# A change to a kernel

A Trainium2 kernel in raw Bass. Each change is traced through the code before it is run; then its result is given, and at the end why.

## The inputs

From the reference program:

~~~python
D_MODEL = 1024
BATCH = 1
SEQ = 2048
DEPTH = 2
DEC_BATCH = 1
DEC_SEQ = 32
PAST_LEN = 512
CHUNK = 64
EPS = 1e-6
H_A = 4
DK_A = 64
DV_A = 128
GATE_RANK_A = 16
GATE_NORM_A = 16.0
W_A = H_A * DV_A
H_B = 8
KVH_B = 2
G_B = H_B // KVH_B
HD_B = 64
W_B = H_B * HD_B
WINDOW = 128
WINDOW_CHUNKS = WINDOW // CHUNK
N_BUCKETS = 32
MAX_DISTANCE = 128
D_INNER_C = 2 * D_MODEL
P_C = 64
H_C = D_INNER_C // P_C
G_C = 4
HPG_C = H_C // G_C
N_C = 128
CONV_W = 4
CONV_DIM = D_INNER_C + 2 * G_C * N_C
N_AB = (DEPTH + 1) // 2
N_CL = DEPTH // 2
SPLIT_AB = (H_A * DK_A, H_A * DK_A, W_A, GATE_RANK_A, W_A, W_B, KVH_B * HD_B, KVH_B * HD_B, W_B)
D_IN_AB = 2 * H_A * DK_A + 2 * W_A + GATE_RANK_A + 2 * W_B + 2 * KVH_B * HD_B
SPLIT_C = (D_INNER_C, CONV_DIM, H_C)
D_IN_C = D_INNER_C + CONV_DIM + H_C
kernel_name = 'hybrid_gla_swa_ssd_stream_step'
F32 = jnp.float32
_drawn_inputs = setup_inputs
def setup_inputs(seed: int = 0) -> dict:
    key = jax.random.key(seed)
    ks = jax.random.split(key, 32)
    def nrm(i, shape, scale):
        return jax.random.normal(ks[i], shape, F32) * scale
    win_rows = min(WINDOW, PAST_LEN)
    dt0 = jnp.exp(jax.random.uniform(ks[20], (N_CL, H_C), F32) * (math.log(0.1) - math.log(0.001)) + math.log(0.001))
    dt_bias = dt0 + jnp.log(-jnp.expm1(-dt0))
    return {
        'x_prompt': nrm(0, (BATCH, SEQ, D_MODEL), 1.0),
        'x_sample': nrm(1, (DEC_BATCH, DEC_SEQ, D_MODEL), 1.0),
        'cache_swa_k': nrm(2, (N_AB, DEC_BATCH, win_rows, KVH_B, HD_B), 1.0),
        'cache_swa_v': nrm(3, (N_AB, DEC_BATCH, win_rows, KVH_B, HD_B), 1.0),
        'state_gla': nrm(4, (N_AB, DEC_BATCH, H_A, DK_A, DV_A), 0.5),
        'state_ssd': nrm(5, (N_CL, DEC_BATCH, H_C, P_C, N_C), 0.5),
        'state_conv': nrm(6, (N_CL, DEC_BATCH, CONV_W - 1, CONV_DIM), 1.0),
        'rms_g': 1.0 + nrm(7, (DEPTH, D_MODEL), 0.02),
        'w_in_ab': nrm(8, (N_AB, D_MODEL, D_IN_AB), D_MODEL ** -0.5),
        'w_gate_up_a': nrm(9, (N_AB, GATE_RANK_A, H_A * DK_A), GATE_RANK_A ** -0.5),
        'b_gate_a': nrm(10, (N_AB, H_A * DK_A), 0.1),
        'g_out_a': 1.0 + nrm(11, (N_AB, DV_A), 0.02),
        'g_q_b': 1.0 + nrm(12, (N_AB, HD_B), 0.02),
        'g_k_b': 1.0 + nrm(13, (N_AB, HD_B), 0.02),
        'sink_b': nrm(14, (N_AB, H_B), 0.5),
        'rel_bias': nrm(15, (N_BUCKETS, H_B), 0.5),
        'w_out_ab': nrm(16, (N_AB, W_A + W_B, D_MODEL), (W_A + W_B) ** -0.5),
        'w_in_c': nrm(17, (N_CL, D_MODEL, D_IN_C), D_MODEL ** -0.5),
        'conv_w_c': nrm(18, (N_CL, CONV_W, CONV_DIM), CONV_W ** -0.5),
        'conv_b_c': nrm(19, (N_CL, CONV_DIM), 0.02),
        'dt_bias_c': dt_bias,
        'a_log_c': jnp.log(jax.random.uniform(ks[21], (N_CL, H_C), F32, 1.0, 16.0)),
        'd_skip_c': 1.0 + nrm(22, (N_CL, H_C), 0.1),
        'g_y_c': 1.0 + nrm(23, (N_CL, D_INNER_C), 0.02),
        'w_out_c': nrm(24, (N_CL, D_INNER_C, D_MODEL), D_INNER_C ** -0.5),
    }
def setup_inputs(seed=0):
    import zlib
    import numpy as np
    out = dict(_drawn_inputs(seed))
    spreads = {}
    factors = {'g_out_a': 4.422, 'g_q_b': 8.0, 'g_k_b': 2.836, 'sink_b': 8.0, 'g_y_c': 4.055}
    for name, (base, spread) in spreads.items():
        noise = np.random.default_rng([zlib.crc32(name.encode()), seed]).standard_normal(out[name].shape)
        drawn = base * np.exp(spread * noise) if base else spread * noise
        out[name] = jnp.asarray(drawn.astype(out[name].dtype))
    for name, factor in factors.items():
        out[name] = (out[name] * factor).astype(out[name].dtype)
    return out
~~~

## The kernel

This version passes the check below. Parts that the changes do not touch are left out, as marked.

~~~python
from contextlib import ExitStack
import numpy as np
import concourse.bass as bass
from concourse import mybir
ALU = mybir.AluOpType
ACT = mybir.ActivationFunctionType
AX = mybir.AxisListType
F32 = mybir.dt.float32
U32 = mybir.dt.uint32
F32R = mybir.dt.float32r
P = 128
DM = 1024
KT = DM // P
SEQ, DEC = 2048, 32
NT = 1 + SEQ // P
EPS = 1e-6
HA, DK, DV, RANK = 4, 64, 128, 16
HB, KVH, HD = 8, 2, 64
NBUCK, WIN = 32, 128
GC, HPG, PC, NC, HC = 4, 8, 64, 128, 32
DI = 2048
GW = DI // GC
# ... lines 23 to 70 left out
def bc(ap, n):
    a, b = ap.shape
    return ap.unsqueeze(2).to_broadcast([a, b, n])
def two_views(nc, stack, raw, low, shape):
    with ExitStack() as first:
        r = first.enter_context(nc.sbuf_tensor(raw, shape, F32))
    return r, stack.enter_context(nc.sbuf_tensor(low, shape, F32R))
# ... lines 78 to 90 left out
def program(nc, a, o):
    ctx = ExitStack()
    with ctx:
        psum = [ctx.enter_context(nc.psum_tensor(f"bank{i}", [P, 512], F32)) for i in range(8)]
        def sb(name, shape, stack=ctx):
            return stack.enter_context(nc.sbuf_tensor(name, shape, F32))
        c = {}
        c["ident"] = sb("ident", [P, P])
# ... lines 99 to 142 left out
def setup(nc, a, c, d, w, psum):
    with ExitStack() as ctx:
        def sb(name, shape):
            return ctx.enter_context(nc.sbuf_tensor(name, shape, F32))
# ... lines 147 to 229 left out
                nc.tensor.transpose(psum[k][:, 0:n], src[:, :], c["ident"][0:n, 0:n]).then_inc(s["cols_full"], 1)
    return s
class Tile:
    def __init__(self, t, odd=0):
        self.t, self.fixed = t, isinstance(t, int)
        self.buf = (t if self.fixed else odd) % 2
        self.sample = self.fixed and t == 0
        self.R = DEC if self.sample else P
        self.nth2 = t + 2 - self.buf
# ... lines 239 to 248 left out
def since(eng, sem, x, back, n=1):
    if not x.fixed or x.t >= back:
        eng.wait_ge(sem, n * (x.t - back + 1))
def layer_gla(nc, a, o, c, d, w, psum):
    with ExitStack() as ctx:
        def sb(name, shape, dtype=F32):
            return ctx.enter_context(nc.sbuf_tensor(name, shape, dtype))
# ... lines 256 to 276 left out
        oh, ol = sb("oa_high", [P, 4, P], F32R), sb("oa_low", [P, 4, P], F32R)
# ... lines 278 to 481 left out
        def _(dve):
# ... lines 483 to 563 left out
            def variance_o(x):
                R = x.R
                dve.wait_ge(s["o_sq"], x.t + 1)
                V.tensor_scalar(st[0:R, 12:16], st[0:R, 8:12], 1.0 / DV, EPS, ALU.mult, ALU.add).then_inc(s["o_var"], 1)
            def gated(x):
# ... lines 569 to 573 left out
                z3 = zt[0:R, :].rearrange("p (h v) -> p h v", h=HA)
# ... lines 575 to 613 left out
        def _(pe):
            M, T = nc.tensor.matmul, nc.tensor.transpose
# ... lines 616 to 656 left out
            def gate_low(x):
                pe.wait_ge(s["vg_copied"], x.t + 1)
                since(pe, s["b_scal"], x, 1)
                T(B_G[0:RANK, 0:x.R], vg[x.buf][0:x.R, 512 + 256:512 + A_VG], c["ident"][0:x.R, 0:x.R]).then_inc(s["glt_full"], 1)
# ... lines 661 to 728 left out
def layer_swa(nc, a, o, c, d, w, psum):
    with ExitStack() as ctx:
        def sb(name, shape, dtype=F32):
            return ctx.enter_context(nc.sbuf_tensor(name, shape, dtype))
# ... lines 733 to 739 left out
        oh, ol = sb("oT_high", [P, KT, P], F32R), sb("oT_low", [P, KT, P], F32R)
# ... lines 741 to 746 left out
        zb = [sb(f"zb{i}", [P, HB * HD]) for i in range(2)]
        qn = sb("qn", [P, HB * HD])
        qT = sb("qT", [P, HB // 2, P])
        sqk = sb("sqk", [P, P])
        kdup = sb("kdup", [P, KVH, 2, HD])
        kz = sb("kz", [P, KVH, 2, 2 * P])
        vcur = sb("vcur", [P, KVH * HD])
        vprev = sb("vprev", [P, KVH * HD])
        sc = sb("sc", [P, HB, 2 * P])
        pT = sb("pT", [P, 2, 4, P])
        st = sb("st_b", [P, 64])
        st2 = sb("st2", [P, 64])
        st3 = sb("st3", [P, 32])
        dtw = sb("dtw", [HC, 3, P])
        dtac = sb("dtac", [HC, 2, P])
# ... lines 762 to 779 stand in the diff
            wo = a["w_out_ab"][0].rearrange("(k p) n -> k p n", p=P)
            def weights(k):
                sp.wait_ge(s["w_low"], k + 1)
# ... lines 783 to 799 left out
            def store_x1(x):
                sp.wait_ge(s["x1_made"], x.t + 1)
                sp.dma_start(d["x1"][x.t][0:x.R, :], x1[0:x.R, :]).then_inc(s["x1_out"], 16)
            def store_h1(x):
                t, R = x.t, x.R
                sp.wait_ge(s["h2_half"], 2 * t + 2)
                for dst, src in ((d["h1h"], h1h), (d["h1l"], h1l)):
                    sp.dma_start(dst[t].rearrange("p (k r) -> p k r", k=KT)[:, :, 0:R], src[:, :, 0:R].bitcast(F32)).then_inc(s["hT_out"], 16)
            def store_dt(x):
# ... lines 809 to 811 left out
                sp.wait_ge(s["dtok_made"], t + 1)
                sp.dma_start(d["dtok"][t][0:R, :], dtok[0:R, :]).then_inc(s["dt_out"], 16)
            def start(x, n):
# ... lines 815 to 818 left out
                sp.dma_start(vprev[:, :], a["cache_swa_v"][0, 0].rearrange("r k e -> r (k e)")).then_inc(s["kcache_in"], 16)
# ... lines 820 to 833 left out
                sp.dma_start(o["swa_v_sample"][0, 0].rearrange("r k e -> r (k e)"), vcur[0:DEC, :]).then_inc(s["fin_out"], 16)
# ... lines 835 to 862 left out
            sp.dma_start(o["swa_v_prompt"][0, 0].rearrange("r k e -> r (k e)"), vcur[:, :]).then_inc(s["fin_out"], 16)
# ... lines 864 to 868 left out
        def _(pool):
            nc.gpsimd.memset(kz[:, :, :, :], 0.0).then_inc(s["init0"], 1)
            nc.gpsimd.memset(vcur[:, :], 0.0).then_inc(s["init0"], 1)
            pool.wait_ge(s["bias_in"], 32)
            nc.gpsimd.tensor_tensor(bias[:, :, :], bias[:, :, :],
                                    band.unsqueeze(1).to_broadcast([P, HB, 2 * P]), ALU.add).then_inc(s["bias_made"], 1)
# ... lines 875 to 878 left out
            def shift(t):
# ... lines 880 to 886 left out
                pool.wait_ge(s["pv_full"], 2 * t + 2)
                pool.sem_inc(s["pool_step"], 1)
                nc.gpsimd.tensor_copy(vprev[:, :], vcur[:, :]).then_inc(s["kv_shifted"], 1)
# ... lines 890 to 893 left out
        def _(act):
            A = nc.scalar.activation
            cq, cp, cn, cdt = (Chain(act, y) for y in (s["act_q"], s["act_p"], s["act_n"], s["act_dt"]))
            def weights_high(k):
                if k < KT:
                    act.wait_ge(c["wb_in"][k], 32)
                    A(wh[:, k, :], raw[:, k, :], ACT.Copy, scale=c["vec"][:, V_RMS0 + k:V_RMS0 + k + 1]).then_inc(s["w_high"], 1)
                else:
                    act.wait_ge(wo_in[k - KT], 16)
                    A(vh[:, k - KT, :], raw[:, k - KT, :], ACT.Copy).then_inc(s["w_high"], 1)
            def softmax(x, half):
# ... lines 905 to 908 left out
                for h in range(4 * half, 4 * half + 4):
                    ins = A(sc[0:R, h, 0:nk], sc[0:R, h, 0:nk], ACT.Exp, bias=st2[0:R, 8 + h:9 + h],
# ... lines 911 to 916 left out
            def weights_turned(x, half):
                R = x.R
                act.wait_ge(s["pt_full"], 2 * x.t + half + 1)
                if half == 0:
                    since(act, s["pv_full"], x, 1, 2)
                else:
# ... lines 923 to 932 stand in the diff
                for k in range(KT):
                    A(xh[:, k, :], xr[:, k, :], ACT.Copy, scale=c["vec"][:, V_RMS1 + k:V_RMS1 + k + 1]).then_inc(c["x_high"], 1)
            def x1_squares(x):
                R = x.R
                cn.tile(x.t)
                act.wait_ge(s["x1_made"], x.t + 1)
                since(act, s["dt_full"], x, 1)
                since(act, s["h2_half"], x, 1, 2)
                A(xn[0:R, :], x1[0:R, :], ACT.Square, accum_out=st2[0:R, 48:49]).then_inc(s["x1_sq"], 1)
                act.wait_ge(s["x1_var"], x.t + 1)
                cn(A(st2[0:R, 50:51], st2[0:R, 49:50], ACT.Ln))
                A(st2[0:R, 51:52], st2[0:R, 50:51], ACT.Exp, scale=-0.5).then_inc(s["x1_ln"], 1)
            def x1_normed(x):
                R = x.R
                act.wait_ge(s["x1_rstd"], x.t + 1)
                A(xn[0:R, :], x1[0:R, :], ACT.Copy, scale=st2[0:R, 53:54]).then_inc(s["xn2_made"], 1)
            def x1_high(x):
                since(act, s["hT_out"], x, 1, 32)
# ... lines 951 to 960 stand in the diff
                act.wait_ge(s["dt_full"], t + 1)
                A(dtw[:, 0, 0:R], B_DT[0:HC, 0:R], ACT.Abs, bias=c["dtb"][:, 0:1]).then_inc(s["dt_abs"], 1)
                act.wait_ge(s["dt_abs"], t + 1)
                cdt(A(dtw[:, 1, 0:R], dtw[:, 0, 0:R], ACT.Exp, scale=-1.0))
                A(dtw[:, 1, 0:R], dtw[:, 1, 0:R], ACT.Ln, bias=1.0).then_inc(s["dt_ln"], 1)
            def squares(x):
# ... lines 967 to 972 left out
                A(qn[0:R, :], B_QB[0:R, :], ACT.Square).then_inc(s["qb_sq"], 1)
                act.wait_ge(s["qb_var"], t + 1)
                cq(A(st[0:R, 34:44], st[0:R, 24:34], ACT.Ln))
                A(st[0:R, 44:54], st[0:R, 34:44], ACT.Exp, scale=-0.5).then_inc(s["qb_ln"], 1)
# ... lines 977 to 983 stand in the diff
                R = x.R
                since(act, s["kv_shifted"], x, 1, 2)
                if not x.sample:
                    act.wait_ge(s["fin_out"], 32)
                A(vcur[0:R, :], kvin[0:R, P:2 * P], ACT.Copy).then_inc(s["v_copied"], 1)
                act.wait_ge(s["ktr_full"], x.t + 1)
                kp = B_KT[:, 0:KVH * P].rearrange("p (j r) -> p j r", j=KVH)
                A(kz[0:HD, :, 0, P:P + R], kp[0:HD, :, 0:R], ACT.Copy)
                A(kz[HD:P, :, 1, P:P + R], kp[HD:P, :, 0:R], ACT.Copy).then_inc(s["kz_made"], 1)
            def start(x, n):
# ... lines 994 to 999 left out
                A(kz[HD:P, :, 1, 0:P], B_KT[HD:P, 0:KVH * P].rearrange("p (j r) -> p j r", j=KVH), ACT.Copy).then_inc(s["kcache_kept"], 1)
# ... lines 1001 to 1005 left out
            def step(x, n, m):
                first = x.fixed and x.t == 0
                before = None if first else Tile(x.t - 1, 1 - x.buf)
# ... lines 1009 to 1012 left out
                    x1_normed(before)
                softmax(x, 1)
# ... lines 1015 to 1026 stand in the diff
                softmax(x, 0)
# ... lines 1028 to 1038 stand in the diff
                quarters(x)
                x1_high(x)
                time_step(x)
            tiles(start, step, end, act)
        @block.vector
        def _(dve):
            V = nc.vector
            cq, ck, cm, cd, cn, cdt = (Chain(dve, y) for y in (
# ... lines 1047 to 1058 left out
            def scores(x):
# ... lines 1060 to 1069 left out
                for b in range(4):
                    dve.wait_ge(s["sc_full"], 4 * t + 2 * (b // 2) + 2)
                    h = 4 * (b // 2) + b % 2
                    V.tensor_tensor(sc[0:R, h:h + 3:2, 0:nk],
                                    B_SC[b][0:R, :].rearrange("p (f k) -> p f k", f=2)[:, :, 0:nk],
                                    bias[0:R, h:h + 3:2, 0:nk], ALU.add).then_inc(s["sc_added"], 1)
                dve.wait_ge(s["sc_added"], 4 * t + 4)
                cm(V.tensor_reduce(st3[0:R, 16:24], sc[0:R, :, 0:nk], AX.X, ALU.max))
                cm(V.tensor_tensor(st3[0:R, 16:24], st3[0:R, 16:24], c["sink"][0:R, :], ALU.max))
                V.tensor_tensor(st2[0:R, 32:40], c["sink"][0:R, :], st3[0:R, 16:24], ALU.subtract)
                V.tensor_scalar(st2[0:R, 8:16], st3[0:R, 16:24], -1.0, None, ALU.mult).then_inc(s["mx_made"], 1)
            def window_sums(x):
                R = x.R
                cd.tile(x.t)
                dve.wait_ge(s["p_made"], 2 * x.t + 2)
                cd(V.tensor_tensor(st3[0:R, 24:32], st2[0:R, 16:24], st2[0:R, 24:32], ALU.add))
# ... lines 1086 to 1092 stand in the diff
                if half == 0:
                    since(dve, s["pv_full"], x, 1, 2)
                else:
# ... lines 1096 to 1110 stand in the diff
                    dve.wait_ge(c["x_high"], k + 1)
                    V.scalar_tensor_tensor(xl[:, k, :], xr[:, k, :], c["vec"][:, V_RMS1 + k:V_RMS1 + k + 1],
                                           xh[:, k, :].bitcast(F32), ALU.mult, ALU.subtract).then_inc(c["x_low"], 1)
            def residual(x):
                R = x.R
                dve.wait_ge(s["x1_in"], 16 * x.t + 16)
                for n in range(2):
                    dve.wait_ge(s["out_full"], 2 * x.t + n + 1)
                    ins = V.tensor_tensor(x1[0:R, 512 * n:512 * n + 512], x1[0:R, 512 * n:512 * n + 512],
                                          B_OUT[n][0:R, :], ALU.add)
                ins.then_inc(s["x1_made"], 1)
            def variance_x1(x):
                R = x.R
                dve.wait_ge(s["x1_sq"], x.t + 1)
                V.tensor_scalar(st2[0:R, 49:50], st2[0:R, 48:49], 1.0 / DM, EPS, ALU.mult, ALU.add).then_inc(s["x1_var"], 1)
            def norm_x1(x):
                R = x.R
                cn.tile(x.t)
                dve.wait_ge(s["x1_ln"], x.t + 1)
                newton(cn, st2[0:R, 51:52], st2[0:R, 49:50], st2[0:R, 52:53], st2[0:R, 53:54]).then_inc(s["x1_rstd"], 1)
            def turned_x1(x):
                t, R = x.t, x.R
                for k in range(2):
                    if k == 0:
                        since(dve, s["h2_half"], x, 1, 2)
                    dve.wait_ge(s["h2_full"], 2 * t + k + 1)
                    V.tensor_copy(h1T[:, 4 * k:4 * k + 4, 0:R],
                                  B_H2[k][:, :].rearrange("p (k r) -> p k r", k=4)[:, :, 0:R]).then_inc(s["h2_copied"], 1)
            def x1_low(x):
                t, R = x.t, x.R
                since(dve, s["hT_out"], x, 1, 32)
                for k in range(2):
                    dve.wait_ge(s["h2_high"], 2 * t + k + 1)
                    V.tensor_tensor(h1l[:, 4 * k:4 * k + 4, 0:R], h1T[:, 4 * k:4 * k + 4, 0:R],
                                    h1h[:, 4 * k:4 * k + 4, 0:R].bitcast(F32), ALU.subtract).then_inc(s["h2_half"], 1)
            def time_step(x):
                t, R = x.t, x.R
                cdt.tile(t)
                dve.wait_ge(s["dt_abs"], t + 1)
                cdt(V.tensor_scalar(dtw[:, 2, 0:R], B_DT[0:HC, 0:R], c["dtb"][:, 0:1], 0.0, ALU.add, ALU.max))
                dve.wait_ge(s["dt_ln"], t + 1)
                since(dve, s["dt_out"], x, 1, 32)
                cdt(V.tensor_tensor(dtac[:, 0, 0:R], dtw[:, 2, 0:R], dtw[:, 1, 0:R], ALU.add))
                cdt(V.tensor_scalar(dtw[:, 2, 0:R], dtac[:, 0, 0:R], c["acol"][:, 0:1], None, ALU.mult))
                V.tensor_tensor_scan(dtac[:, 1, 0:R], c["ones"][0:HC, 0:R], dtw[:, 2, 0:R], 0.0, ALU.mult, ALU.add).then_inc(s["dtac_made"], 1)
            def time_step_tok(x):
                R = x.R
                dve.wait_ge(s["dttr_full"], x.t + 1)
                V.tensor_copy(dtok[0:R, :].rearrange("p (g e h) -> p e g h", g=GC, e=2),
                              B_DTT[0:R, P:P + 2 * HC].rearrange("p (e g h) -> p e g h", e=2, g=GC)).then_inc(s["dtok_made"], 1)
            def variances(x):
# ... lines 1162 to 1168 left out
                V.tensor_scalar(st[0:R, 32:34], st2[0:R, 40:42], 1.0 / HD, EPS, ALU.mult, ALU.add).then_inc(s["qb_var"], 1)
            def window_in(x):
# ... lines 1171 to 1174 left out
                V.tensor_tensor(qn[0:R, :].rearrange("p (h e) -> p h e", h=HB),
                                B_QB[0:R, :].rearrange("p (h e) -> p h e", h=HB),
                                bc(st3[0:R, 0:8], HD), ALU.mult).then_inc(s["qn_made"], 1)
# ... lines 1178 to 1188 left out
            def window_gate(x):
                R = x.R
                dve.wait_ge(s["zb_tanh"], x.t + 1)
                zt = zb[x.buf][0:R, :]
                V.scalar_tensor_tensor(zt, zt, 1.0, B_ZB[0:R, :], ALU.add, ALU.mult).then_inc(s["zb_made"], 1)
            def queries_turned(x):
                dve.wait_ge(s["qtr_full"], x.t + 1)
                since(dve, s["sc_full"], x, 1, 4)
                V.tensor_scalar(qT[:, :, 0:x.R], B_QT[:, :].rearrange("p (k r) -> p k r", k=4)[:, :, 0:x.R],
                                c["vec"][:, V_GQ:V_GQ + 1], None, ALU.mult).then_inc(s["qT_made"], 1)
            def start(x, n):
                V.tensor_reduce(fold[:, :], c["ident"][:, :].rearrange("p (j h) -> p h j", h=HC), AX.X, ALU.add).then_inc(s["fold_made"], 1)
# ... lines 1201 to 1208 left out
            def step(x, n, m):
                first = x.fixed and x.t == 0
                before = None if first else Tile(x.t - 1, 1 - x.buf)
# ... lines 1212 to 1218 left out
                window_sums(x)
                weights_turned(x, 0)
                variances(n)
# ... lines 1222 to 1235 stand in the diff
                scores(x)
                variance_x1(before)
                norm_x1(before)
                window_sums(x)
# ... lines 1240 to 1251 stand in the diff
                norm_x1(x)
                turned_x1(x)
                x1_low(x)
                time_step(x)
# ... lines 1256 to 1258 left out
        def _(pe):
            M, T = nc.tensor.matmul, nc.tensor.transpose
# ... lines 1261 to 1269 left out
            def queries(x):
                pe.wait_ge(s["h_in"], 32 * x.t + 32)
                since(pe, s["qT_made"], x, 1)
                project(B_QB[0:x.R, :], x, 0, s["qb_full"])
            def gate(x, lo=0, hi=KT):
                if lo == 0:
                    since(pe, s["zb_made"], x, 1)
                project(B_ZB[0:x.R, :], x, 512, s["zb_full"], lo, hi)
            def scores(x):
# ... lines 1279 to 1286 stand in the diff
                            out = B_SC[2 * j + e][0:R, 2 * P * (pr % 2):2 * P * (pr % 2) + nk]
                            ins = M(out, qT[lo:hi, pr, 0:R], kz[lo:hi, j, e, 0:nk], start=True, stop=True)
                    ins.then_inc(s["sc_full"], 2)
            def turn_weights(x, half):
                R = x.R
                pe.wait_ge(s["p_made"], 2 * x.t + half + 1)
                pe.wait_ge(s["sc_added"], 4 * x.t + 4)
                for kt in range(2):
                    n = P if kt == 0 else R
                    for h in range(4):
                        ins = T(B_PT[2 * half + kt][0:n, h * P:h * P + R], sc[0:R, 4 * half + h, kt * P:kt * P + n], c["ident"][0:R, 0:R])
                ins.then_inc(s["pt_full"], 1)
            def weighted(x, half):
                R = x.R
# ... lines 1301 to 1310 stand in the diff
                    if x.sample:
                        pe.wait_ge(s["w_low"], KT + k + 1)
                    for p, (y, wt) in enumerate(((oh, vh), (oh, vl), (ol, vh))):
                        ins = M(B_OUT[n][0:x.R, :], y[:, k, 0:x.R], wt[:, k, 512 * n:512 * n + 512],
                                start=(k == 0 and p == 0), stop=(k == KT - 1 and p == 2))
                return ins
            def output_start(x, n, lo, hi):
# ... lines 1318 to 1337 stand in the diff
                for k in range(KT):
                    ins = T(B_H2[k // 4][:, (k % 4) * P:(k % 4) * P + R], xn[0:R, k * P:(k + 1) * P], c["ident"][0:R, 0:R])
                    if k % 4 == 3:
                        ins.then_inc(s["h2_full"], 1)
            def steps_in(x):
                t, R = x.t, x.R
# ... lines 1344 to 1349 stand in the diff
                ins.then_inc(s["dtq_full"], 1)
            def steps_sum(x):
                pe.wait_ge(s["dtq_copied"], x.t + 1)
                if x.sample:
                    pe.wait_ge(s["fold_made"], 1)
                M(B_DT[0:HC, 0:x.R], fold[:, :], dtq[:, 0:x.R], start=True, stop=True).then_inc(s["dt_full"], 1)
            def time_step(x):
                R = x.R
                pe.wait_ge(s["init0"], 2)
                pe.wait_ge(s["dtac_made"], x.t + 1)
                for e in range(2):
                    ins = T(B_DTT[0:R, P + e * HC:P + (e + 1) * HC], dtac[:, e, 0:R], c["ident"][0:HC, 0:HC])
                ins.then_inc(s["dttr_full"], 1)
# ... lines 1363 to 1383 left out
            def step(x, n, m):
                first = x.fixed and x.t == 0
                before = None if first else Tile(x.t - 1, 1 - x.buf)
# ... lines 1387 to 1389 left out
                turn_weights(x, 0)
                if before is not None:
# ... lines 1392 to 1429 stand in the diff
                time_step(x)
            tiles(start, step, end, pe)
    return s
def layer_c(nc, a, o, c, d, region, wc, psum):
    with ExitStack() as ctx:
        def sb(name, shape, dtype=F32):
            return ctx.enter_context(nc.sbuf_tensor(name, shape, dtype))
        xh, xl, _, zr = c_weights(region)
        zl = region[1][:, 2 * KT * CG:].rearrange("p (k n) -> p k n", k=KT)
        zh = sb("wz_high", [P, KT, GW], F32R)
# ... lines 1440 to 1447 left out
        ed = sb("ed", [P, HPG, P])
        cbm = sb("cbm", [P, P])
        bt = sb("b_tok", [P, P])
        xdt = sb("xdt", [P, GW])
# ... lines 1452 to 1454 left out
        yb = sb("yb", [P, GW])
# ... lines 1456 to 1463 left out
        s = names(nc, "c", """zw_high zw_low h_in0 h_in1 ac_in s0_in
            act_norm dve_conv dve_y dve_w dve_norm pool_chain pool_step tail_set
            uj_full uj_made conv0_made conv_made x_tanh xc_made z_full z_tanh zs_made
            ed_made e_made xtr_full bt_made cb_full cbm_made m_made xdt_made xd_made xw_made eac_made
            inter_full inter_used intra_full intra_used sup_full st_new
            yb_made y_sq y_var y_ln y_rstd yn_made ytr_full yT_made y_out
# ... lines 1470 to 1476 stand in the diff
            def __init__(self, g, v, odd, first, par):
                self.g, self.v, self.first, self.par = g, v, first, par
# ... lines 1479 to 1504 left out
        def done(eng, sem, x, n=1):
            if x is not None:
                eng.wait_ge(sem, n * (x.u + 1))
# ... lines 1508 to 1621 left out
        def _(act):
# ... lines 1623 to 1629 left out
            def channels(h):
                v = h.v
                act.wait_ge(s["tail_set"], v + 1)
                if h.first:
                    for n, i in enumerate(h.slots):
                        act.wait_ge(s["uj_full"], 3 * v + n + 1)
                        A(ub[:, i, 3:3 + DEC], B_U[n % 2][:, 0:DEC], ACT.Copy)
                        A(ub[:, i, UP:UW], B_U[n % 2][:, DEC:DEC + 2 * P], ACT.Copy).then_inc(s["uj_made"], 1)
                else:
                    act.wait_ge(s["uj_full"], 3 * v + 2)
                    A(ub[:, h.lo:h.lo + 2, UP:UW], B_U[0][:, :].rearrange("p (j r) -> p j r", j=2), ACT.Copy).then_inc(s["uj_made"], 2)
                    act.wait_ge(s["uj_full"], 3 * v + 3)
                    A(ub[:, h.lo + 2, UP:UW], B_U[1][:, 0:2 * P], ACT.Copy).then_inc(s["uj_made"], 1)
# ... lines 1643 to 1656 left out
            def norm_sum(x):
                done(act, s["yb_made"], x)
                A(yn[0:x.R, :], yb[0:x.R, :], ACT.Square, accum_out=st[0:x.R, 0:1]).then_inc(s["y_sq"], 1)
            def norm(x):
# ... lines 1661 to 1666 left out
                A(yn[0:R, :], yb[0:R, :], ACT.Copy, scale=st[0:R, 5:6]).then_inc(s["yn_made"], 1)
                act.preload_act_table_set("exp_and_others")
            def weights_high(g):
                act.wait_ge(c["wx_in"], 48 * (g + 1))
                act.wait_ge(s["uj_full"], 48 * g)
                for k in range(KT):
                    A(xh[:, k, :], xr[:, k, :], ACT.Copy, scale=rms(k)).then_inc(c["x_high"], 1)
            def gate_weights_high(g):
                for k in range(KT):
                    if k % 4 == 0:
                        act.wait_ge(c[f"wz_in{k // 4}"], 16 * (g + 1))
                    A(zh[:, k, :], zr[:, k, :], ACT.Copy, scale=rms(k)).then_inc(s["zw_high"], 1)
# ... lines 1679 to 1686 left out
            def step(cur, nxt, prv):
# ... lines 1688 to 1698 left out
                A(ed[0:R, :, 0:R], ed[0:R, :, 0:R], ACT.Exp).then_inc(s["e_made"], 1)
# ... lines 1700 to 1719 left out
        def _(dve):
# ... lines 1721 to 1739 left out
            def taps(h, which):
# ... lines 1741 to 1743 left out
                for tap in which:
                    for i in h.slots:
                        ct = slot_ct(h.g, i)
                        y = acc[h.par][:, i, h.c0:AW]
                        ins = V.scalar_tensor_tensor(y, ub[:, i, h.c0 + tap:AW + tap], c["convw"][:, tap * CT + ct:tap * CT + ct + 1],
                                                     y, ALU.mult, ALU.add)
# ... lines 1750 to 1753 left out
            def activated(h):
                dve.wait_ge(s["x_tanh"], h.v + 1)
                y = acc[h.par][:, h.lo:h.lo + 3, h.c0:AW]
                V.scalar_tensor_tensor(y, th[:, :, h.c0:AW], 1.0, y, ALU.add, ALU.mult).then_inc(s["xc_made"], 1)
# ... lines 1758 to 1770 stand in the diff
            def norm(x):
                R = x.R
                cn.tile(x.u)
# ... lines 1774 to 1776 left out
                V.scalar_tensor_tensor(st[0:R, 5:6], st[0:R, 4:5], 1.5, st[0:R, 3:4], ALU.add, ALU.mult).then_inc(s["y_rstd"], 1)
            def variance(x):
                done(dve, s["y_sq"], x)
                V.tensor_scalar(st[0:x.R, 1:2], st[0:x.R, 0:1], 1.0 / GW, 4.0 * EPS, ALU.mult, ALU.add).then_inc(s["y_var"], 1)
            def turned(x, before):
# ... lines 1782 to 1784 left out
                V.tensor_tensor(yT[:, :, 0:R], B_YT[:, :].rearrange("p (k r) -> p k r", k=4)[:, :, 0:R],
                                bc(c["vec"][:, V_GY + 4 * g:V_GY + 4 * g + 4], R), ALU.mult).then_inc(s["yT_made"], 1)
            def gate(x):
                done(dve, s["z_tanh"], x)
                z = zs[x.buf][0:x.R, :]
                V.scalar_tensor_tensor(z, z, 1.0, B_Z[0:x.R, :], ALU.add, ALU.mult).then_inc(s["zs_made"], 1)
            def scan(x, before, nxt):
# ... lines 1792 to 1794 left out
                V.tensor_tensor(heads(xdt[0:R, :]), heads(B_XT[0:R, :]), bc(dtk[0:R, 0:HPG], PC), ALU.mult).then_inc(s["xdt_made"], 1)
                done(dve, s["cb_full"], x)
                V.tensor_copy(bt[0:R, :], B_CB[0:R, 0:P]).then_inc(s["bt_made"], 1)
                V.tensor_tensor(cbm[0:R, 0:R], B_CB[0:R, P:P + R], c["causal"][0:R, 0:R], ALU.mult).then_inc(s["cbm_made"], 1)
                done(dve, s["e_made"], x)
                done(dve, s["xdt_made"], x)
                V.tensor_tensor(heads(xw[0:R, :]), heads(xdt[0:R, :]), bc(ed[0:R, :, R - 1], PC), ALU.mult).then_inc(s["xw_made"], 1)
# ... lines 1802 to 1807 left out
                V.tensor_tensor(heads(xd[0:R, :]), heads(B_XT[0:R, :]), bc(c["dskip"][0:R, g * HPG:(g + 1) * HPG], PC), ALU.mult).then_inc(s["xd_made"], 1)
# ... lines 1809 to 1811 left out
                V.tensor_tensor(heads(yb[0:R, :]), heads(B_INTER[0:R, :]), bc(eac[0:R, :], PC), ALU.mult).then_inc(s["inter_used"], 1)
# ... lines 1813 to 1820 left out
                V.tensor_tensor(ST[:, :], ST[:, :], B_SUP[:, :], ALU.add).then_inc(s["st_new"], 1)
# ... lines 1822 to 1825 left out
            def gate_weights_low(g):
                for k in range(KT):
                    dve.wait_ge(s["zw_high"], KT * g + k + 1)
                    V.scalar_tensor_tensor(zl[:, k, :], zr[:, k, :], rms(k), zh[:, k, :].bitcast(F32), ALU.mult, ALU.subtract).then_inc(s["zw_low"], 1)
# ... lines 1830 to 1872 left out
        def _(pe):
            M, T = nc.tensor.matmul, nc.tensor.transpose
# ... lines 1875 to 1939 left out
            def step(cur, nxt, prv):
# ... lines 1941 to 1948 left out
                if prv is not None and not alone(cur):
                    turned(prv)
                pe.wait_ge(s["xc_made"], cur.halves)
# ... lines 1952 to 1958 stand in the diff
                M(B_INTER[0:R, :], y[:, 1, off:off + R], ST[:, :], start=True, stop=True).then_inc(s["inter_full"], 1)
                if h is not None:
                    channels(h, cur, 1)
# ... lines 1962 to 1972 stand in the diff
                if cur.sample:
                    export(cur, prv, 0)
                if cur.last:
                    export(cur, prv, 1)
# ... lines 1977 to 1983 left out
def project_c(nc, a, o, c, d, region, wc, psum):
    with ExitStack() as ctx:
        def sb(name, shape, dtype=F32):
            return ctx.enter_context(nc.sbuf_tensor(name, shape, dtype))
# ... lines 1988 to 2033 left out
        def _(act):
            def y_high(x):
                act.wait_ge(y_in[x.buf], 8 * x.nth2)
                since(act, s["sum_full"], x, 2, 2)
                nc.scalar.activation(yh[x.buf][:, :, 0:x.R], yT[x.buf][:, :, 0:x.R], ACT.Copy).then_inc(s["y_high"], 1)
            def start(x, n):
                for n in range(2):
                    act.wait_ge((c["wc_in"], s["wc1_in"])[n], 16)
                    for k in range(K):
                        if n == 0 and k == 5:
                            y_high(x)
                        nc.scalar.activation(high[n][:, k, :], raw[n][:, k, :], ACT.Copy).then_inc(s["w_high"], 1)
# ... lines 2046 to 2051 left out
        def _(dve):
            V = nc.vector
            for i in range(2):
                dve.wait_ge(s["tail_full"], i + 1)
                V.tensor_copy(tl[i][:, :], psum[6 + i][0:3 * CT, 0:P]).then_inc(s["tail_copied"], 1)
# ... lines 2057 to 2060 left out
            def sums(x):
                dve.wait_ge(x_in[x.buf], 8 * x.nth2)
                for n in range(2):
                    y = x1[x.buf][0:x.R, N * n:N * n + N]
                    dve.wait_ge(s["sum_full"], 2 * x.t + n + 1)
                    V.tensor_tensor(y, y, B_SUM[x.buf][n][0:x.R, :], ALU.add).then_inc(s["sum_made"], 1)
# ... lines 2067 to 2078 left out
        def _(pe):
# ... lines 2080 to 2094 left out
            def start(x, n):
                for i in range(2):
                    nc.tensor.transpose(psum[6 + i][0:3 * CT, 0:P], c["tails"][:, i, :, :].rearrange("p j c -> p (j c)"), c["ident"][:, :]).then_inc(s["tail_full"], 1)
# ... lines 2098 to 2111 left out
    half, exact = NBUCK // 2, NBUCK // 4
# ... lines 2113 to 2131 left out
    ins = {n: nc.dram_tensor(f"in_{n}", v.shape, F32, kind="ExternalInput").ap() for n, v in arrays.items()}
# ... lines 2133 to 2136 left out
~~~

## The check

Each version is built for the chip and then run in the instruction-level simulator with its race detector on. The run must end, and the outputs must be finite and agree with the reference within bounds. A version can fail by a data race, a semaphore race, a deadlock, NaN or inf, wrong values, a read of memory that it has not written, or a refusal by the build. The simulator fills memory that was never written with NaN and refuses most reads of bytes that still belong to an earlier tile.

## Change 1, to the kernel above

~~~diff
--- before.py
+++ after.py
@@ -762,18 +762,21 @@
         dtok = sb("dtok_t", [P, 2 * HC])
         dtq = sb("dt_quarters", [P, P])
         fold = sb("dt_fold", [P, HC])
+        gT = sb("gate_T", [P, 4, P])
         s = names(nc, "swa", """wo_in0 wo_in1 wo_in2 wo_in3 wo_in4 wo_in5 wo_in6 wo_in7 bias_in bias_made bprev_out bprev_in wdt_made w_high w_low kcache_in h_in kv_in oa_in x1_in fin_out x1_out hT_out dt_out
             act_q act_p act_n act_dt dve_q dve_k dve_m dve_d dve_n dve_dt
             init0 kcache_full kcache_kept pool_step kv_shifted bias_set
             qb_full qb_sq q_summed kv_sq v_copied qb_var qb_ln qn_made kn_made qtr_full qT_made ktr_full kz_made
             zb_full zb_tanh zb_made sc_full sc_added mx_made p_made pt_full pt0_copied pt1_copied pv_full pv_taken
-            otr_b ob_high ob_low out_full x1_made x1_sq x1_var x1_ln x1_rstd xn2_made h2_full h2_copied h2_high h2_half
+            zw_made gt_full gt_copied ob_high ob_low out_full x1_made x1_sq x1_var x1_ln x1_rstd xn2_made h2_full h2_copied h2_high h2_half
             dtq_full dtq_copied fold_made dt_full dt_abs dt_ln dtac_made dttr_full dtok_made""")
         block = ctx.enter_context(nc.Block())
         xp = a["x_prompt"][0].rearrange("(t r) m -> t r m", r=P)
         B_SC = psum[0:4]
-        B_PT, B_PV, B_OTB, B_KT, B_QB, B_ZB, B_OUT = psum[0:4], psum[0:2], psum[2], psum[3], psum[4], psum[6], (psum[5], psum[7])
-        B_QT, B_H2, B_DT, B_DTT, B_DTQ = B_QB, (psum[5], psum[7]), psum[7], psum[7], psum[7]
+        B_PT, B_PV, B_GT, B_KT, B_QB, B_ZB, B_OUT = psum[0:4], psum[0], psum[1], psum[3], psum[4], psum[6], (psum[5], psum[7])
+        B_QT, B_H2, B_DT, B_DTT, B_DTQ = B_QB, (psum[5], psum[7]), psum[2], psum[2], psum[2]
+        og_of = lambda x: zb[x.buf][:, :].rearrange("p (k r) -> p k r", k=4)
+        by_head = lambda bank, R: bank[:, :].rearrange("p (k r) -> p k r", k=4)[:, :, 0:R]
         wo_in = [s[f"wo_in{k}"] for k in range(KT)]
         @block.sync
         def _(sp):
@@ -923,10 +926,18 @@
                     act.wait_ge(s["pv_full"], 2 * x.t + 1)
                 A(pT[:, 0, :, 0:R], B_PT[2 * half][:, :].rearrange("p (h r) -> p h r", h=4)[:, :, 0:R],
                   ACT.Copy).then_inc(s["pt0_copied"], 1)
+            def gate_turned(x):
+                act.wait_ge(s["gt_full"], x.t + 1)
+                since(act, s["pv_taken"], x, 1)
+                A(gT[:, :, 0:x.R], by_head(B_GT, x.R), ACT.Copy).then_inc(s["gt_copied"], 1)
             def ob_high(x):
-                act.wait_ge(s["otr_b"], x.t + 1)
+                act.wait_ge(s["pv_taken"], x.t + 1)
                 since(act, s["out_full"], x, 1, 2)
-                A(oh[:, 4:8, 0:x.R], B_OTB[:, :].rearrange("p (k r) -> p k r", k=4)[:, :, 0:x.R], ACT.Copy).then_inc(s["ob_high"], 1)
+                A(oh[:, 4:8, 0:x.R], og_of(x)[:, :, 0:x.R], ACT.Copy).then_inc(s["ob_high"], 1)
+            def quarters(x):
+                act.wait_ge(s["dtq_full"], x.t + 1)
+                since(act, s["dt_full"], x, 1)
+                A(dtq[:, 0:x.R], B_DTQ[:, 2 * P:2 * P + x.R], ACT.Copy).then_inc(s["dtq_copied"], 1)
             def channel_weights_high():
                 act.wait_ge(c["wx_in"], 48)
                 act.wait_ge(s["zb_full"], NT)
@@ -951,10 +962,6 @@
                 for k in range(2):
                     act.wait_ge(s["h2_copied"], 2 * x.t + k + 1)
                     A(h1h[:, 4 * k:4 * k + 4, 0:x.R], h1T[:, 4 * k:4 * k + 4, 0:x.R], ACT.Copy).then_inc(s["h2_high"], 1)
-            def quarters(x):
-                act.wait_ge(s["dtq_full"], x.t + 1)
-                since(act, s["dt_full"], x, 1)
-                A(dtq[:, 0:x.R], B_DTQ[:, 2 * P:2 * P + x.R], ACT.Copy).then_inc(s["dtq_copied"], 1)
             def time_step(x):
                 t, R = x.t, x.R
                 cdt.tile(t)
@@ -977,7 +984,7 @@
             def window_gate(x):
                 act.preload_act_table_set("exp_and_others")
                 act.wait_ge(s["zb_full"], x.t + 1)
-                since(act, s["otr_b"], x, 2)
+                since(act, s["ob_low"], x, 2)
                 A(zb[x.buf][0:x.R, :], B_ZB[0:x.R, :], ACT.Tanh, scale=0.5).then_inc(s["zb_tanh"], 1)
                 act.preload_act_table_set("natural_log_exp_and_others")
             def keys_turned(x):
@@ -1015,12 +1022,15 @@
                 weights_turned(x, 0)
                 squares(n)
                 if before is not None:
+                    x1_high(before)
+                weights_turned(x, 1)
+                gate_turned(x)
+                window_gate(n)
+                if before is not None:
                     quarters(before)
-                    x1_high(before)
+                ob_high(x)
+                if before is not None:
                     time_step(before)
-                window_gate(n)
-                weights_turned(x, 1)
-                ob_high(x)
                 keys_turned(n)
             def end(x):
                 x1_squares(Tile(x.t - 1))
@@ -1028,11 +1038,12 @@
                 x1_normed(Tile(x.t - 1))
                 softmax(x, 1)
                 weights_turned(x, 0)
+                x1_high(Tile(x.t - 1))
+                weights_turned(x, 1)
+                gate_turned(x)
                 quarters(Tile(x.t - 1))
-                x1_high(Tile(x.t - 1))
+                ob_high(x)
                 time_step(Tile(x.t - 1))
-                weights_turned(x, 1)
-                ob_high(x)
                 channel_weights_high()
                 x1_squares(x)
                 x1_normed(x)
@@ -1086,7 +1097,7 @@
                 cd(V.tensor_scalar(st3[0:R, 24:32], st3[0:R, 24:32], 2.0, None, ALU.mult))
                 cd(V.reciprocal(st3[0:R, 24:32], st3[0:R, 24:32]))
                 z3 = zb[x.buf][0:R, :].rearrange("p (h v) -> p h v", h=HB)
-                cd(V.tensor_tensor(z3, z3, bc(st3[0:R, 24:32], HD), ALU.mult))
+                V.tensor_tensor(z3, z3, bc(st3[0:R, 24:32], HD), ALU.mult).then_inc(s["zw_made"], 1)
             def weights_turned(x, half):
                 R = x.R
                 dve.wait_ge(s["pt_full"], 2 * x.t + half + 1)
@@ -1096,15 +1107,14 @@
                     dve.wait_ge(s["pv_full"], 2 * x.t + 1)
                 V.tensor_copy(pT[0:R, 1, :, 0:R],
                               B_PT[2 * half + 1][0:R, :].rearrange("p (h r) -> p h r", h=4)[:, :, 0:R]).then_inc(s["pt1_copied"], 1)
-            def weighted(x, half):
-                R = x.R
-                dve.wait_ge(s["pv_full"], 2 * x.t + half + 1)
-                zh = zb[x.buf][0:R, 256 * half:256 * half + 256].rearrange("p (h v) -> p h v", h=4)
-                V.tensor_tensor(zh, B_PV[half][0:R, :].rearrange("p (h v) -> p h v", h=4)[:, :, HD * half:HD * half + HD],
-                                zh, ALU.mult).then_inc(s["pv_taken"], 1)
+            def weighted(x):
+                R = x.R
+                dve.wait_ge(s["pv_full"], 2 * x.t + 2)
+                dve.wait_ge(s["gt_copied"], x.t + 1)
+                V.tensor_tensor(og_of(x)[:, :, 0:R], by_head(B_PV, R), gT[:, :, 0:R], ALU.mult).then_inc(s["pv_taken"], 1)
             def ob_low(x):
                 dve.wait_ge(s["ob_high"], x.t + 1)
-                V.tensor_tensor(ol[:, 4:8, 0:x.R], B_OTB[:, :].rearrange("p (k r) -> p k r", k=4)[:, :, 0:x.R],
+                V.tensor_tensor(ol[:, 4:8, 0:x.R], og_of(x)[:, :, 0:x.R],
                                 oh[:, 4:8, 0:x.R].bitcast(F32), ALU.subtract).then_inc(s["ob_low"], 1)
             def channel_weights_low():
                 for k in range(KT):
@@ -1222,14 +1232,14 @@
                 window_in(n)
                 if before is not None:
                     x1_low(before)
+                weights_turned(x, 1)
+                weighted(x)
+                window_gate(n)
+                ob_low(x)
+                queries_turned(n)
+                if before is not None:
                     time_step(before)
                     time_step_tok(before)
-                weights_turned(x, 1)
-                weighted(x, 0)
-                window_gate(n)
-                weighted(x, 1)
-                queries_turned(n)
-                ob_low(x)
             def end(x):
                 before = Tile(x.t - 1)
                 residual(before)
@@ -1240,12 +1250,11 @@
                 weights_turned(x, 0)
                 turned_x1(before)
                 x1_low(before)
+                weights_turned(x, 1)
+                weighted(x)
+                ob_low(x)
                 time_step(before)
-                weights_turned(x, 1)
-                weighted(x, 0)
                 time_step_tok(before)
-                weighted(x, 1)
-                ob_low(x)
                 channel_weights_low()
                 residual(x)
                 variance_x1(x)
@@ -1279,8 +1288,8 @@
                 R, nk = x.R, P + x.R
                 pe.wait_ge(s["kz_made"], x.t + 1)
                 pe.wait_ge(s["qT_made"], x.t + 1)
-                since(pe, s["pv_taken"], x, 1, 2)
-                since(pe, s["ob_low"], x, 1)
+                since(pe, s["pv_taken"], x, 1)
+                since(pe, s["dtok_made"], x, 2)
                 for j in range(2):
                     for pr in (2 * j, 2 * j + 1):
                         for e, (lo, hi) in enumerate(((0, HD), (HD, P))):
@@ -1301,10 +1310,12 @@
                 pe.wait_ge(s["pt0_copied"], 2 * x.t + half + 1)
                 pe.wait_ge(s["pt1_copied"], 2 * x.t + half + 1)
                 pe.wait_ge(s["v_copied"], x.t + 1)
-                for h in range(4):
-                    out = B_PV[half][0:R, h * P:(h + 1) * P]
-                    M(out, pT[:, 0, h, 0:R], vprev[:, :], start=True, stop=False)
-                    ins = M(out, pT[0:R, 1, h, 0:R], vcur[0:R, :], start=False, stop=True)
+                own, k = slice(half * HD, (half + 1) * HD), 2 * half
+                out = by_head(B_PV, R)
+                for e in range(2):
+                    M(out[e * HD:(e + 1) * HD, k:k + 2, :], vprev[:, own], pT[:, 0, e:4:2, 0:R], start=True, stop=False)
+                for e in range(2):
+                    ins = M(out[e * HD:(e + 1) * HD, k:k + 2, :], vcur[0:R, own], pT[0:R, 1, e:4:2, 0:R], start=False, stop=True)
                 ins.then_inc(s["pv_full"], 1)
             def partial(x, n, lo, hi):
                 for k in range(lo, hi):
@@ -1318,20 +1329,19 @@
                 if n == 0:
                     pe.wait_ge(s["oa_in"], 32 * x.t + 32)
                     since(pe, s["h2_copied"], x, 1, 2)
-                else:
-                    since(pe, s["dtok_made"], x, 1)
                 partial(x, n, lo, hi)
-            def turn_ob(x):
-                R = x.R
+            def turn_gate(x):
+                R = x.R
+                pe.wait_ge(s["zw_made"], x.t + 1)
+                pe.wait_ge(s["pt1_copied"], 2 * x.t + 1)
+                since(pe, s["gt_copied"], x, 1)
                 for k in range(4):
-                    if k % 2 == 0:
-                        pe.wait_ge(s["pv_taken"], 2 * x.t + 1 + k // 2)
-                    ins = T(B_OTB[:, k * P:k * P + R], zb[x.buf][0:R, k * P:(k + 1) * P], c["ident"][0:R, 0:R])
-                ins.then_inc(s["otr_b"], 1)
-            def output_end(x):
-                pe.wait_ge(s["ob_low"], x.t + 1)
-                for n in range(2):
-                    partial(x, n, 4, KT).then_inc(s["out_full"], 1)
+                    ins = T(B_GT[:, k * P:k * P + R], zb[x.buf][0:R, k * P:(k + 1) * P], c["ident"][0:R, 0:R])
+                ins.then_inc(s["gt_full"], 1)
+            def output_end(x, n):
+                if n == 0:
+                    pe.wait_ge(s["ob_low"], x.t + 1)
+                partial(x, n, 4, KT).then_inc(s["out_full"], 1)
             def turn_x1(x):
                 R = x.R
                 pe.wait_ge(s["xn2_made"], x.t + 1)
@@ -1344,6 +1354,8 @@
                 pe.wait_ge(s["h2_copied"], 2 * t + 2)
                 if x.sample:
                     pe.wait_ge(s["wdt_made"], 1)
+                if t + 1 < NT if x.fixed else True:
+                    pe.wait_ge(s["pt0_copied"], 2 * t + 4)
                 for k in range(KT):
                     j = HC * (k % 4)
                     ins = M(B_DTQ[j:j + HC, 2 * P:2 * P + R], wdt[:, k, :], h1T[:, k, 0:R], start=(k < 4), stop=(k >= 4))
@@ -1392,38 +1404,38 @@
                     turn_x1(before)
                 gate(n, 2, KT)
                 turn_weights(x, 1)
+                turn_gate(x)
+                output_start(x, 0, 0, 4)
                 if before is not None:
                     steps_in(before)
-                output_start(x, 0, 0, 1)
+                weighted(x, 0)
+                weighted(x, 1)
+                output_start(x, 1, 0, 2)
                 if before is not None:
                     steps_sum(before)
-                partial(x, 0, 1, 4)
-                if before is not None:
-                    time_step(before)
-                weighted(x, 0)
-                output_start(x, 1, 0, 1)
-                weighted(x, 1)
-                partial(x, 1, 1, 2)
-                turn_ob(x)
                 turn_q(n)
                 turn_k(n)
                 partial(x, 1, 2, 4)
-                output_end(x)
+                output_end(x, 0)
+                if before is not None:
+                    time_step(before)
+                output_end(x, 1)
             def end(x):
                 before = Tile(x.t - 1)
                 scores(x)
                 turn_weights(x, 0)
                 turn_x1(before)
+                turn_weights(x, 1)
+                turn_gate(x)
+                output_start(x, 0, 0, 4)
                 steps_in(before)
-                turn_weights(x, 1)
-                steps_sum(before)
                 weighted(x, 0)
-                time_step(before)
-                output_start(x, 0, 0, 4)
                 weighted(x, 1)
                 output_start(x, 1, 0, 4)
-                turn_ob(x)
-                output_end(x)
+                steps_sum(before)
+                output_end(x, 0)
+                time_step(before)
+                output_end(x, 1)
                 turn_x1(x)
                 steps_in(x)
                 steps_sum(x)
@@ -1470,7 +1482,7 @@
             s0_full exp_full srow_made state_out""")
         block = ctx.enter_context(nc.Block())
         (B_U, B_Z, B_YT, B_XT, B_CB, B_INTER, B_INTRA, B_SUP, B_STATE) = (
-            psum[0:2], psum[2], psum[3], psum[4], psum[5], psum[6], (psum[7], psum[5]), psum[4], psum[3])
+            psum[0:2], psum[2], psum[3], psum[4], psum[5], psum[6], psum[7], psum[4], psum[3])
         SLOT_W = (GW, GW + NC, 0, P, 2 * P, 3 * P)
         slot_ct = lambda g, i: (16 + g, 20 + g, 4 * g, 4 * g + 1, 4 * g + 2, 4 * g + 3)[i]
         class Half:
@@ -1758,13 +1770,8 @@
             def heads_sum(x):
                 R = x.R
                 cy.tile(x.u)
-                for half in range(2):
-                    dve.wait_ge(s["intra_full"], 2 * x.u + half + 1)
-                    yv = yb[0:R, 256 * half:256 * half + 256].rearrange("p (q e c) -> p q e c", q=2, e=2)
-                    iv = B_INTRA[half][0:R, :].rearrange("p (q f e c) -> p q f e c", q=2, f=2, e=2)
-                    for e in range(2):
-                        ins = V.tensor_tensor(yv[:, :, e, :], yv[:, :, e, :], iv[:, :, e, e, :], ALU.add)
-                ins.then_inc(s["intra_used"], 1)
+                done(dve, s["intra_full"], x)
+                V.tensor_tensor(yb[0:R, :], yb[0:R, :], B_INTRA[0:R, :], ALU.add).then_inc(s["intra_used"], 1)
                 done(dve, s["intra_used"], x)
                 done(dve, s["zs_made"], x)
                 V.tensor_tensor(yb[0:R, :], yb[0:R, :], zs[x.buf][0:R, :], ALU.mult).then_inc(s["yb_made"], 1)
@@ -1952,7 +1959,7 @@
                 for j in range(4):
                     ins = T(B_XT[0:R, j * P:(j + 1) * P], y[:, 2 + j, off:off + R], c["ident"][:, :])
                 ins.then_inc(s["xtr_full"], 1)
-                done(pe, s["intra_used"], prv)
+                done(pe, s["cbm_made"], prv)
                 T(B_CB[0:R, 0:P], y[:, 0, off:off + R], c["ident"][:, :])
                 M(B_CB[0:R, P:P + R], y[:, 0, off:off + R], y[:, 1, off:off + R], start=True, stop=True).then_inc(s["cb_full"], 1)
                 done(pe, s["inter_used"], prv)
@@ -1962,11 +1969,10 @@
                 done(pe, s["m_made"], cur)
                 if alone(cur):
                     turned(prv)
+                done(pe, s["intra_used"], prv)
                 for n in range(HPG):
-                    ins = M(B_INTRA[n // 4][0:R, (n % 4) * P:(n % 4 + 1) * P], ed[0:R, n, 0:R],
-                            xdt[0:R, (n // 2) * P:(n // 2 + 1) * P], start=True, stop=True)
-                    if n % 4 == 3:
-                        ins.then_inc(s["intra_full"], 1)
+                    ins = M(B_INTRA[0:R, n * PC:(n + 1) * PC], ed[0:R, n, 0:R], xdt[0:R, n * PC:(n + 1) * PC], start=True, stop=True)
+                ins.then_inc(s["intra_full"], 1)
                 done(pe, s["xw_made"], cur)
                 done(pe, s["xd_made"], cur)
                 M(B_SUP[:, :], bt[0:R, :], xw[0:R, :], start=True, stop=True).then_inc(s["sup_full"], 1)
~~~

### Trace

1. The diff, hunk by hunk.
 - Buffers and names: adds `gT` [P, 4, P]. Semaphores `zw_made gt_full gt_copied` replace `otr_b`. `B_PV` becomes `psum[0]`, `B_GT` is `psum[1]`, and `B_DT`, `B_DTT`, `B_DTQ` move from `psum[7]` to `psum[2]`. `og_of` and `by_head` are added.
 - ACT: new `gate_turned`; `ob_high` reads `zb`; `quarters` moves; `window_gate` waits on `ob_low`; `step` and `end` are reordered.
 - DVE: `window_sums` increments `zw_made`; `weighted` is one multiply per tile; `ob_low` reads `zb`; `step` and `end` are reordered.
 - PE: `scores` waits change; `weighted` computes the transposed product; `turn_gate` replaces `turn_ob`; `output_end` is split by n; `steps_in` gains a wait on `pt0_copied`; `step` and `end` are reordered.
 - layer_c: `B_INTRA` is the single bank `psum[7]`, `heads_sum` is one add, `intra_full` is once per unit, and the `B_CB` guard becomes `cbm_made`.

2. Are the new `weighted` matmuls legal and correctly indexed? For half 1, `own` = 64:128 and k = 2. `vprev[:, own]` is [128, 64], `pT[:, 0, e:4:2, 0:R]` is [128, 2, R], and the output is partitions 64e to 64e+63 by columns [2, R]. Local head n = e + 2i lands at k + i, partition half e. That is global channel 64(4·half + n) = 128(2·half + i) + 64e, which matches the `zb` channel order turned in blocks of 128. N is 256 at R = 128, within one bank. The shapes and indices close.

3. Do the interleaved groups lose partial sums? The order is start e=0, start e=1, accumulate e=0, accumulate e=1, all in `psum[0]`. The Trainium skill's PSUM page says a first matmul clears bits over the bank times the quadrants written. e=0 touches quadrants 0 and 1, e=1 touches 2 and 3, so neither clears the other. Half 1's start clears bits of half 0's columns, but those sums are complete and only bits are cleared. Closed.

4. Bank reuse for `B_PV` and `B_GT`. Half 0 turned weights use banks 0 and 1. PE `weighted(x, 0)` waits `pt0_copied` 2t+1, so bank 0 has been read. `turn_gate` waits `pt1_copied` 2t+1, so bank 1 has been read. Half 1 uses banks 2 and 3. The next `scores` waits `pv_taken` ≥ t+1, and `weighted` on DVE waits both `pv_full` 2t+2 and `gt_copied` t+1, so banks 0 and 1 are free. Closed.

5. `gT` and `zb`. `gT` is written by ACT before `gt_copied`, and DVE waits for that before reading. ACT overwrites it only after `since(act, s["pv_taken"], x, 1)`. `zb` is read by the PE transposes that increment `gt_full`, after `zw_made`. DVE overwrites `zb` only after `gt_copied`, which follows `gt_full`. `ob_high` waits `pv_taken` t+1, and `ob_low` waits `ob_high`. The DVE multiply has one PSUM operand and one SBUF operand, so it is legal. Closed.

6. `B_DTQ` is now in `psum[2]`, shared with half 1's turned weights. The new guard in `steps_in` is `pe.wait_ge(s["pt0_copied"], 2 * t + 4)` under `t + 1 < NT if x.fixed else True`. With x = before = tile 0, 1 < 17 holds and the wait is for 4. Tile 0 supplies counts 1 and 2; tile 1 half 0 supplies 3, and tile 1 half 1 supplies 4. The target is exactly the ACT read of bank 2 for tile 1, so as a bank guard it is aimed correctly. Can that fourth increment arrive while PE stands there?

7. The fourth `pt0_copied` comes from ACT `weights_turned(x, 1)` with x = tile 1. Its waits are `pt_full` ≥ 2·1+1+1 = 4 and, on the `else` branch, `act.wait_ge(s["pv_full"], 2 * x.t + 1)` = 3. The reason is that `pT[:, 0]` is one buffer shared by both halves, so half 0's matmuls must have read it first.
 `pv_full` is incremented by PE `weighted`, once per half. Tile 0 gives 2, and the third is `weighted(tile 1, 0)`.

8. PE order in `step` for tile 1, after the change: `turn_weights(x, 1)`, `turn_gate(x)`, `output_start(x, 0, 0, 4)`, `steps_in(before)`, `weighted(x, 0)`, `weighted(x, 1)`. `steps_in(before)` stands before `weighted(x, 0)`.
 - PE waits at `steps_in` for `pt0_copied` ≥ 4.
 - ACT waits in `weights_turned(x, 1)` for `pv_full` ≥ 3.
 - `pv_full` 3 needs `weighted(x, 0)`, behind PE's wait.
 PE's queue cannot pass that wait, and ACT is in order. The cycle has two edges. Is another producer of `pv_full` or `pt0_copied` possible? The value targets 2t+half+1 leave room for exactly one increment per half; the printed Pool code only waits on `pv_full`. The cycle stands.

9. Does tile 0 avoid it? `before` is None there, so `steps_in` is not called and `weighted(tile 0, 0)` follows directly. Tile 0 proceeds. The first stop is tile 1. A middle trip, t = 8, has PE waiting for 2·7+4 = 18 and ACT waiting for `pv_full` 17, with 16 done: the same cycle. In `end`, x = tile 16: `steps_in(before)` again precedes `weighted(x, 0)`, with before.t = 15 and a wait of 34, of the same form. Only the final `steps_in(x)` with t = 16 skips the wait.

10. Could something fail before tile 1's stop? DVE `weights_turned(x, 1)` has the matching `pv_full` wait, so it also stands. `turn_gate` for tile 1 needs `zw_made` 2, from `window_sums` earlier on DVE, and `pt1_copied` 3, from half 0; both arrive. `output_start` waits `h2_copied` 2, supplied by `turned_x1(before)`, whose PE half `turn_x1(before)` is already issued. So PE does reach `steps_in`.
 `scores(tile 1)` writes banks 0 to 3. The `dtok_made` wait with back 2 is absent at t = 1, and no time-step work has used bank 2 yet. No race is seen there.

11. layer_c, briefly. `ed` against `xdt[n*PC:(n+1)*PC]` writes 64 columns per head, eight to a 512-column bank, each complete in itself. The `B_CB` bank 5 is guarded by `cbm_made`, which follows the `bt` copy on DVE. Bank 7 is guarded by `intra_used`. It is never reached in any case.

12. Space: `gT` adds 2 KiB per partition. The total cannot be formed from the printed lines.

13. Weighing: the indices, quadrants and bank hand-offs close. The one fault is the new `pt0_copied` 2t+4 wait placed before `weighted(x, 0)`, against ACT's `pv_full` 2x.t+1 wait. It is unconditional on every schedule from tile 1. The forecast is a deadlock between PE and ACT.

Verdict before the run: it deadlocks (chance of passing: 3 in 100).

### Result

The version deadlocked.

~~~text
DeadlockException: Deadlock detected!
simulate(): machine quiescent with 39 timeline(s) still parked — deadlock:
  core 0 I-2567: parked on SemWait { wait: SyncWait { sync_type: semaphore, id: 211, ant_name: Some("swa_dtac_made"), wait_mode: sem_ge_imm, wait_value: Some(1), wait_reg: None }, receive_overhead_ns: 0 }
  core 0 I-2814: parked on SemWait { wait: SyncWait { sync_type: semaphore, id: 187, ant_name: Some("swa_pv_full"), wait_mode: sem_ge_reg, wait_value: None, wait_reg: Some("Pool_tmp_2811") }, receive_overhead_ns: 8 }
  core 0 I-2949: parked on SemWait { wait: SyncWait { sync_type: semaphore, id: 187, ant_name: Some("swa_pv_full"), wait_mode: sem_ge_imm, wait_value: Some(3), wait_reg: None }, receive_overhead_ns: 8 }
  core 0 I-3562: parked on SemWait { wait: SyncWait { sync_type: semaphore, id: 187, ant_name: Some("swa_pv_full"), wait_mode: sem_ge_imm, wait_value: Some(3), wait_reg: None }, receive_overhead_ns: 7 }
  core 0 I-4564: parked on SemWait { wait: SyncWait { sync_type: semaphore, id: 185, ant_name: Some("swa_pt0_copied"), wait_mode: sem_ge_imm, wait_value: Some(4), wait_reg: None }, receive_overhead_ns: 29 }
[cut]
~~~

## Trying a fix

Step 8 found this cycle. I-4564, on `swa_pt0_copied` 4, is the PE in `steps_in` for tile 0; I-2949 and I-3562, on `swa_pv_full` 3, match the ACT and DVE `weights_turned` for tile 1. Both printed PE schedules need `steps_in(before)` after the weighted products.

~~~diff
--- before.py
+++ after.py
@@ -1407,8 +1407,8 @@
                 turn_gate(x)
                 output_start(x, 0, 0, 4)
+                weighted(x, 0)
+                weighted(x, 1)
                 if before is not None:
                     steps_in(before)
-                weighted(x, 0)
-                weighted(x, 1)
                 output_start(x, 1, 0, 2)
                 if before is not None:
@@ -1429,7 +1429,7 @@
                 turn_gate(x)
                 output_start(x, 0, 0, 4)
-                steps_in(before)
                 weighted(x, 0)
                 weighted(x, 1)
+                steps_in(before)
                 output_start(x, 1, 0, 4)
                 steps_sum(before)
~~~

`weighted(x, 0)` now supplies the count that ACT and DVE await, and `weighted(x, 1)` already waits for the copy of bank 2 that guards `steps_in`. `quarters` still receives `dtq_full` before `ob_high`, and `steps_sum` follows, so no new cycle shows. No count or buffer changes. The remaining risk is a fault hidden behind the stop, mostly in `layer_c`, whose left-out lines may use the altered semaphores; a pass is likely. Chance of passing: 83 in 100.

The patched version passed the check.

The run confirms that the cycle is gone and that no other fault shows in the simulator; the patched version was not run on a chip. The patch cures the fault. "after the weighted products" is more than needed: following `weighted(x, 0)` alone would break the cycle. At the chosen place `weighted(x, 1)` already waits for the same `pt0_copied` count. Given up is only the place of `steps_in` before the weighted products, where its own wait could never end; the two hunks were not tested apart.

## Why change 1 failed

The rule comes from the code: `pT` is one buffer for both halves, so the half 1 copies stand behind the PE's `weighted(x, 0)`, and a PE wait for such a copy has to come after it. Before the change `steps_in` had no `pt0_copied` wait, because `B_DTQ` was in `psum[7]`. A chip would hang too, since the circular waits are in the program itself.

The trace in hindsight. The forecast of a deadlock was right, and by the real cause. Steps 6 to 8 decided it, and they hold.

Step 10 rested on a left-out line: the call of `turned_x1(before)` in DVE `step` is not printed. The failing run settles it, since the PE did park in `steps_in`. Step 9's passage of tile 0 is settled as well.

The bank, quadrant and index checks of steps 2 to 5 and layer_c in step 11 lie in lines that the patch leaves as they were. The patched version's pass supports them in the simulator, and shows that the space left open in step 12 suffices.

To carry over. When a change adds a wait on one engine, or moves one, follow back what the awaited increment itself waits for, through the other engines too, and check that the same engine does not issue any of it after that wait; here a single staging buffer shared by two halves closed the cycle.
